# A change to a kernel

A Trainium2 kernel in Tile for eight cores. Each change is traced through the code before it is run; then its result is given, and at the end why.

## The inputs

From the reference program:

~~~python
D_MODEL = 2048
BATCH = 1
SEQ = 512
DEPTH = 2
HEAD_DIM = 128
N_MIX_HEADS = 8
GDN_QK_HEADS = 4
MIX_WIDTH = N_MIX_HEADS * HEAD_DIM
GDN_QK_WIDTH = GDN_QK_HEADS * HEAD_DIM
N_MEM = 256
MEM_HEADS = 4
MEM_WIDTH = MEM_HEADS * HEAD_DIM
CONV_WIDTH = 4
GDN_CHUNK = 64
SB_BLOCK = 128
SB_SUB = 32
PEER_HEADS = 4
PEER_NKEYS = 128
PEER_EXPERTS = PEER_NKEYS * PEER_NKEYS
PEER_QDIM = 256
PEER_HALF = PEER_QDIM // 2
PEER_HALF_TOPK = 16
PEER_TOPK = 8
PEER_BLOCK = 128
N_MIXERS = 2
N_GDN_LAYERS = (DEPTH + 1) // 2
N_SB_LAYERS = DEPTH // 2
DN_ALPHA = (2.0 * DEPTH) ** 0.25
DN_BETA = (8.0 * DEPTH) ** -0.25
LN_EPS = 1e-5
RMS_EPS = 1e-6
GDN_CONV_CH = 2 * GDN_QK_WIDTH + MIX_WIDTH
GDN_IN = 2 * GDN_QK_WIDTH + 2 * MIX_WIDTH + 2 * N_MIX_HEADS + MEM_WIDTH
SB_IN = 3 * MIX_WIDTH + MEM_WIDTH
kernel_name = 'hybrid_gdn_stickbreak_peer_deepnorm'
~~~

The reference program's inputs, by name, type and shape, before any split over the cores:

~~~text
x: bfloat16 [1, 512, 2048]
mem: bfloat16 [1, 256, 2048]
gdn_w_in: bfloat16 [1, 2048, 3600]
gdn_conv: bfloat16 [1, 4, 2048]
gdn_a_log: bfloat16 [1, 8]
gdn_dt_bias: bfloat16 [1, 8]
gdn_onorm: bfloat16 [1, 128]
sb_w_in: bfloat16 [1, 2048, 3584]
mem_w_kv: bfloat16 [2, 2048, 1024]
w_out: bfloat16 [2, 1536, 2048]
ln_mix_g: bfloat16 [2, 2048]
ln_mix_b: bfloat16 [2, 2048]
peer_w_q: bfloat16 [2, 2048, 1024]
peer_keys: bfloat16 [2, 2, 128, 128]
peer_u: bfloat16 [2, 16384, 2048]
peer_v: bfloat16 [2, 16384, 2048]
ln_ffn_g: bfloat16 [2, 2048]
ln_ffn_b: bfloat16 [2, 2048]
~~~

## The kernel

This version passes the check below. Parts that the changes do not touch are left out, as marked.

~~~python
import math
from concourse import mybir
import concourse.bass as bass
from concourse.kernels.custom_comms.mesh import tile_mesh_allgather_device, tile_mesh_alltoall_device
AX = ("core_a", "core_b", "hbm")
ALU = mybir.AluOpType
AF = mybir.ActivationFunctionType
F32 = mybir.dt.float32
BF = mybir.dt.bfloat16
U32 = mybir.dt.uint32
I32 = mybir.dt.int32
P = 128
RG = [list(range(8))]
ALPHA = 4.0 ** 0.25
NEG = -1.0e30
NSA, NSG = 11, 6
ORDER = "AAAAGGGG" "GGAAAAGG" "BBBBGGGG" "AAAAGGBB" "BBGGGGAA" "AAGGBBBB" "GGGGAAAA" "GGBBBBGG"
SCALE = 128.0 ** -0.5
def input_shard_spec():
    return {
        "mem_w_kv": (None, None, AX),
        "mem": (None, AX, None),
        "gdn_a_log": (None, AX),
        "gdn_dt_bias": (None, AX),
# ... lines 25 to 27 left out
def kernel(tc, ins, outs):
    nc = tc.nc
    with (
        tc.tile_pool(name="const", bufs=1) as cp,
        tc.tile_pool(name="work", bufs=1) as wp,
        tc.tile_pool(name="psum", bufs=8, space=bass.MemoryType.PSUM) as pp,
    ):
        emit(tc, nc, ins, outs, cp, wp, pp)
def emit(tc, nc, ins, outs, cp, wp, pp):
    X = mybir.AxisListType.X
    nc.scalar.preload_act_table_set("natural_log_exp_and_others")
    def bank(dtype=F32, shape=None):
        n = 512 if dtype == F32 else 1024
        return pp.tile(shape or [P, n], dtype, name="bank")
    def slotA(shape, dtype=BF):
        return wp.tile(shape, dtype, name="sa", bufs=NSA)
    def slotB(shape, dtype=BF):
        return wp.tile(shape, dtype, name="sb", bufs=8)
    probe0 = cp.tile([1, 32], BF, name="probe0")
    gdn_cm = tc.tile_pool(name="gdn", bufs=1)
    gp = gdn_cm.__enter__()
# ... lines 49 to 54 stand in the diff
    conv = ins["gdn_conv"]
    xt = [slotA([P, 2048]) for _ in range(4)]
    for t in range(4):
# ... lines 58 to 82 stand in the diff
        r = []
        for i in rng:
            b = slot([P, 2, 1024])
            nc.sync.dma_start(out=b[:], in_=ins["peer_w_q"][l, i * 256:(i + 1) * 256, :].rearrange("(k p) c -> p k c", p=P))
            r.append(b)
        return r
    def gconst(name, shape, dtype, pool=cp):
        return pool.tile(shape, dtype, name=name)
    trif = gconst("trif", [P, P], F32, gp)
    nc.gpsimd.memset(trif[:], 1.0)
    nc.gpsimd.affine_select(out=trif[:], in_=trif[:], pattern=[[1, P]], compare_op=ALU.is_ge, fill=0.0, base=0, channel_multiplier=-1)
    onesf = gconst("onesf", [P, P], F32, gp)
    nc.gpsimd.memset(onesf[:], 1.0)
    onesb = gconst("onesb", [P, P], BF, gp)
    nc.gpsimd.memset(onesb[:], 1.0)
    mstr = gconst("mstr", [P, P], BF)
    nc.gpsimd.memset(mstr[:], 0.0)
    nc.gpsimd.affine_select(out=mstr[:], in_=mstr[:], pattern=[[1, P]], compare_op=ALU.is_gt, fill=NEG, base=0, channel_multiplier=-1)
    minc = gconst("minc", [P, P], BF, gp)
    nc.gpsimd.memset(minc[:], 0.0)
    nc.gpsimd.affine_select(out=minc[:], in_=minc[:], pattern=[[1, P]], compare_op=ALU.is_ge, fill=NEG, base=0, channel_multiplier=-1)
    id4 = gconst("id4", [P, 2, P], BF, gp)
    for n in range(2):
        nc.gpsimd.tensor_copy(id4[:, n, :], ident[:])
    selh = gconst("selh", [32, 8, 4, 32], BF)
    nc.gpsimd.memset(selh[:], 0.0)
    nc.gpsimd.affine_select(out=selh[:], in_=selh[:], pattern=[[-4, 8], [-1, 4], [0, 32]], compare_op=ALU.not_equal, fill=1.0, base=0, channel_multiplier=1)
    ntri = gconst("ntri", [P, P], BF)
    nc.gpsimd.memset(ntri[:], -1.0)
    nc.gpsimd.affine_select(out=ntri[:], in_=ntri[:], pattern=[[-1, P]], compare_op=ALU.is_ge, fill=0.0, base=0, channel_multiplier=1)
    nones = gconst("nones", [P, P], BF)
    nc.gpsimd.memset(nones[:], -1.0)
    mul01 = gconst("mul01", [P, P], F32)
    nc.gpsimd.memset(mul01[:], 1.0)
    nc.gpsimd.affine_select(out=mul01[:], in_=mul01[:], pattern=[[1, P]], compare_op=ALU.is_gt, fill=0.0, base=0, channel_multiplier=-1)
    iota8 = gconst("iota8", [P, 8], F32)
    nc.gpsimd.iota(iota8[:], pattern=[[1, 8]], base=0, channel_multiplier=0, allow_small_or_imprecise_dtypes=True)
    epsl = gconst("epsl", [P, 4], F32)
# ... lines 121 to 179 stand in the diff
    nc.vector.tensor_tensor(out=hs32[:], in0=hs32[:], in1=ident[:, 96:128], op=ALU.add)
    hs32b = gconst("hs32b", [P, 32], BF)
    nc.vector.tensor_copy(hs32b[:], hs32[:])
    quad = gconst("quad", [P, 4, 32], F32)
# ... lines 184 to 205 stand in the diff
            nc.tensor.matmul(ps[:], lhsT=w[:, kb, :], rhs=xT[:, kb, H * 256:(H + 1) * 256], start=(kb == 0), stop=(kb == 15))
        return ps
    def silu(y, out=None):
        e = gp.tile([P, 256], F32, name="th", bufs=5)
        nc.scalar.activation(e[:], y, AF.Exp, scale=-1.0)
        nc.vector.tensor_scalar(out=e[:], in0=e[:], scalar1=1.0e18, scalar2=None, op0=ALU.min)
        nc.scalar.activation(e[:], e[:], AF.Ln, bias=epsl[:, 3:4])
        nc.scalar.activation(e[:], e[:], AF.Exp, scale=-1.0)
        out = e[:] if out is None else out
        nc.vector.tensor_tensor(out=out, in0=e[:], in1=y, op=ALU.mult)
        return out
    pbt = []
    for i in range(3):
        pb = gp.tile([P, 515], BF, name="pb%d" % i)
        nc.gpsimd.memset(pb[:, 0:3], 0.0)
        pbt.append(pb)
    def padded(ps, i, H):
        nc.scalar.copy(out=pbt[i][:, 3 + H * 256:259 + H * 256], in_=ps[:])
    def conv(i, H):
        cv = bank(F32, [P, 256])
        for tap in range(4):
            nc.tensor.matmul(cv[:], lhsT=diag[:, i * 4 + tap, :], rhs=pbt[i][:, tap + H * 256:tap + H * 256 + 256], start=(tap == 0), stop=(tap == 3))
        return cv
    def row_bcast(H, col0, mask):
        r = bank(F32, [P, 2, P])
        for m in range(2):
            n = H * 2 + m
            for i in range(3):
                nc.tensor.matmul(r[:, m, :], lhsT=parts[i][:, col0 + n:col0 + n + 1].to_broadcast([P, P]), rhs=ident[:], start=(i == 0), stop=(i == 2 and mask is None))
            if mask is not None:
                nc.tensor.matmul(r[:, m, :], lhsT=ident[:], rhs=mask[:], start=False, stop=True)
# ... lines 237 to 242 left out
    def normed(s, i, post):
        sq = gp.tile([P, 256], BF, name="ssq", bufs=2)
        nc.scalar.activation(sq[:], s, AF.Square)
        ps = bank(F32, [P, 256])
        nc.tensor.matmul(ps[:], lhsT=onesb[:], rhs=sq[:], start=True, stop=True)
        rn = gp.tile([P, 256], F32, name="th", bufs=5)
# ... lines 249 to 251 left out
        nc.vector.scalar_tensor_tensor(out=d[:].rearrange("p a b -> p (a b)"), in0=s, scalar=post, in1=rn[:], op0=ALU.mult, op1=ALU.mult)
        return d
    def gates1():
        bac = bank(F32, [P, 4, 2])
        for n in range(4):
            nc.tensor.matmul(bac[:, n, :], lhsT=ba[:, n * P:(n + 1) * P], rhs=hs32[:, bass.DynSlice(ppid, 2, step=8)], start=True, stop=True)
        nc.vector.tensor_scalar(out=yy[:, 0:4], in0=bac[:, :, 1], scalar1=alf[:, 1:2], scalar2=None, op0=ALU.add)
        nc.vector.tensor_scalar(out=yy[:, 4:8], in0=bac[:, :, 0], scalar1=-1.0, scalar2=None, op0=ALU.mult)
# ... lines 260 to 262 left out
        nc.vector.scalar_tensor_tensor(out=spc[:], in0=yy[:], scalar=0.0, in1=ga[:], op0=ALU.max, op1=ALU.add)
        nc.vector.tensor_scalar(out=gcol[:], in0=spc[:, 0:4], scalar1=negA[:], scalar2=-1.0, op0=ALU.mult, op1=ALU.mult)
    def gates2():
# ... lines 266 to 274 left out
        nc.vector.tensor_scalar(out=ngc[:], in0=gcum, scalar1=-1.0, scalar2=None, op0=ALU.mult)
        nc.gpsimd.tensor_scalar(out=ecol[:, 0, :], in0=spc[:, 4:8], scalar1=-1.0, scalar2=0.0, op0=ALU.mult, op1=ALU.add)
# ... lines 277 to 281 left out
    nc.vector.tensor_copy(alf[:], alog[:])
# ... lines 283 to 295 left out
    kmv = cp.tile([P, 2, 2, 256], BF, name="kmv")
    vmem = cp.tile([P, 2, 2, P], BF, name="vmem")
    def mem_attention(ps, l, dst):
        nh = len(dst)
        qmT = wp.tile([P, nh, P], BF, name="qmT", bufs=1)
        nc.scalar.copy(out=qmT[:], in_=ps[:])
# ... lines 302 to 307 left out
        nc.vector.tensor_scalar(out=mx[:], in0=mx[:], scalar1=-SCALE, scalar2=None, op0=ALU.mult)
# ... lines 309 to 316 left out
        for j in range(nh):
            nc.vector.tensor_scalar(out=pb[:, j, :], in0=pe[:, j, :], scalar1=sm[:, j:j + 1], scalar2=None, op0=ALU.mult)
        yield
        tq = bank(BF, [P, 2, nh, P])
        for mt in range(2):
            for j in range(nh):
                nc.tensor.transpose(tq[:, mt, j, :], pb[:, j, mt * P:(mt + 1) * P], ident[:])
        pT = wp.tile([P, 2, nh, P], BF, name="mpT", bufs=1)
        nc.scalar.copy(out=pT[:], in_=tq[:])
# ... lines 326 to 332 left out
    def f_vmem():
        ps = bank(BF, [P, 2, 2, P])
        for l in range(2):
            for mt in range(2):
                nc.tensor.transpose(ps[:, l, mt, :], kmv[:, 1, l, mt * P:(mt + 1) * P], ident[:])
        nc.scalar.copy(out=vmem[:], in_=ps[:])
    kvmine = gp.tile([P, 2, 256], BF, name="kvmine")
    kvps = {}
    def f_kv(l, c):
        if c == 0:
            kvps[l] = bank(F32, [P, 256])
        ps = kvps[l]
        for kb in range(c * 8, c * 8 + 8):
            nc.tensor.matmul(ps[:], lhsT=wkv[l][:, kb, :], rhs=memT[:, :, kb, :], start=(kb == 0), stop=(kb == 15))
        if c == 1:
            evac(1, kvmine[:, l, :], ps[:])
    def f_ag():
        kvall = gp.tile([P, 8, 2, 256], BF, name="memT")
# ... lines 351 to 354 left out
    comb0 = [wp.tile([P, 384], BF, name="comb", bufs=2) for _ in range(2)]
    class Half:
# ... lines 357 to 359 left out
        def proj(h, nm, w, a, b):
            h.ps[nm] = proj(w, h.H, h.ps.get(nm), range(a, b))
        def k1(h):
            padded(h.ps["k"], 1, h.H)
        def k2(h):
            cv = conv(1, h.H)
            h.sk = silu(cv[:])
# ... lines 367 to 370 left out
        def g1(h):
# ... lines 372 to 375 left out
            nc.vector.tensor_tensor(out=U[:], in0=h.e1[:], in1=g[:], op=ALU.mult)
            h.Ul = gp.tile([P, 7, 2, P], BF, name="Ul%d" % h.H)
            for l in range(7):
                eng = nc.vector if l < 4 else nc.gpsimd
                eng.tensor_tensor(out=h.Ul[:, l], in0=U[:], in1=lmask[:, l:l + 1, :].to_broadcast([P, 2, P]), op=ALU.mult)
        def inv_y(h, l):
            y = bank(F32, [P, 2, P])
            for m in range(2):
                nc.tensor.matmul(y[:, m, :], lhsT=h.Ul[:, l, m, :], rhs=(ident[:] if l == 0 else h.Pm[:, m, :]), start=True, stop=True)
            z = gp.tile([P, 2, P], BF, name="invz", bufs=4)
            nc.vector.scalar_tensor_tensor(out=z[:], in0=y[:], scalar=-1.0, in1=id4[:], op0=ALU.mult, op1=ALU.add)
            h.z = z
        def inv_pq(h, l):
            z = h.z
            if l == 0:
                h.Pm = z
                q0 = gp.tile([P, 2, P], BF, name="invq", bufs=4)
                nc.vector.tensor_tensor(out=q0[:], in0=id4[:], in1=h.Ul[:, 0], op=ALU.subtract)
                h.Qm = q0
                return
            if l < 6:
                pn = bank(F32, [P, 2, P])
                for m in range(2):
                    nc.tensor.matmul(pn[:, m, :], lhsT=h.Qm[:, m, :], rhs=z[:, m, :], start=True, stop=True)
                p1 = gp.tile([P, 2, P], BF, name="invp", bufs=4)
                nc.vector.tensor_copy(p1[:], pn[:])
                h.Pm = p1
            qn = bank(F32, [P, 2, P])
            for m in range(2):
                nc.tensor.matmul(qn[:, m, :], lhsT=z[:, m, :], rhs=h.Qm[:, m, :], start=True, stop=True)
            q1 = gp.tile([P, 2, P], BF, name="invq", bufs=4)
            nc.scalar.copy(out=q1[:], in_=qn[:])
            h.Qm = q1
        def q1(h):
            padded(h.ps["q"], 0, h.H)
        def q2(h):
            cv = conv(0, h.H)
            h.sq = silu(cv[:])
        def q3(h):
            h.qn = normed(h.sq, 0, SCALE)
        def v1(h):
            padded(h.ps["v"], 2, h.H)
        def v2(h):
            cv = conv(2, h.H)
            h.vh = gp.tile([P, 2, P], BF, name="vh", bufs=2)
            silu(cv[:], h.vh[:].rearrange("p a b -> p (a b)"))
        def r2(h):
            h.eqqg = gp.tile([P, 2, 2, P], F32, name="eqqg", bufs=2)
            h.KA = gp.tile([P, 2, 256], BF, name="KAh", bufs=2)
            h.VK = gp.tile([P, 2, 256], BF, name="VKh", bufs=2)
            r = row_bcast(h.H, 4, None)
            nc.scalar.activation(h.eqqg[:, 0], r[:], AF.Exp)
        def r3(h):
            h.e2 = decay(h.H, row_bcast(h.H, 4, minc))
        def bc(h, i):
            return eexp[:, i, 2 * h.H:2 * h.H + 2].unsqueeze(2).to_broadcast([P, 2, P])
        def tk(h):
            t = bank(BF, [P, 2, P])
            for m in range(2):
                nc.tensor.transpose(t[:, m, :], h.kh[:, m, :], ident[:])
            nc.vector.tensor_tensor(out=h.VK[:, :, 128:256], in0=t[:], in1=h.bc(1), op=ALU.mult)
            nc.vector.tensor_tensor(out=h.KA[:, :, 0:128], in0=t[:], in1=h.bc(2), op=ALU.mult)
        def g2(h):
            g = bank(F32, [P, 2, P])
            for m in range(2):
                nc.tensor.matmul(g[:, m, :], lhsT=h.kh[:, m, :], rhs=h.qn[:, m, :], start=True, stop=True)
            nc.gpsimd.tensor_tensor(out=h.eqqg[:, 1], in0=h.qn[:], in1=h.eqqg[:, 0], op=ALU.mult)
            nc.vector.tensor_tensor(out=h.KA[:, :, 128:256], in0=h.e2[:], in1=g[:], op=ALU.mult)
        def tv(h):
            t = bank(BF, [P, 2, P])
            for m in range(2):
                nc.tensor.transpose(t[:, m, :], h.vh[:, m, :], ident[:])
            nc.vector.tensor_tensor(out=h.VK[:, :, 0:128], in0=t[:], in1=h.bc(0), op=ALU.mult)
        def qm(h, a, b):
            if a == 0:
                h.qmp = bank(F32, [P, 1, P])
                h.ma = mem_attention(h.qmp, 0, [comb0[h.H]])
            for kb in range(a, b):
                nc.tensor.matmul(h.qmp[:, 0, :], lhsT=wqm0[:, kb, :], rhs=xT4[:, kb, h.H, bass.ds(ptp, 128)], start=(kb == 0), stop=(kb == 15))
        def mem(h):
            next(h.ma)
        def z2(h):
            h.zs = gp.tile([P, 256], F32, name="z2", bufs=2)
            silu(h.ps["z"][:], h.zs[:])
        def uw_(h):
            h.uw = gp.tile([P, 2, 256], BF, name="uwh", bufs=2)
            for m in range(2):
                ps = bank(F32, [P, 256])
                nc.tensor.matmul(ps[:], lhsT=h.Qm[:, m, :], rhs=h.VK[:, m, :], start=True, stop=True)
                evac(m, h.uw[:, m, :], ps[:])
            h.ops = [bank(F32, [P, P]) for _ in range(2)]
            h.GT = gp.tile([P, 2, P], BF, name="GT", bufs=2)
            h.AT = gp.tile([P, 2, P], BF, name="AT", bufs=2)
        def mk_x(h, m):
            n = h.H * 2 + m
            ps = bank(F32, [P, 256])
            nc.tensor.matmul(ps[:], lhsT=h.uw[:, m, 128:256], rhs=h.KA[:, m, :], start=True, stop=True)
            if n < 3:
                nc.vector.scalar_tensor_tensor(out=h.AT[:, m, :], in0=ident[:], scalar=eexp[:, 3, n:n + 1], in1=ps[:, 0:128], op0=ALU.mult, op1=ALU.subtract)
            nc.vector.tensor_tensor(out=h.GT[:, m, :], in0=h.eqqg[:, 1, m, :], in1=ps[:, 128:256], op=ALU.subtract)
        def mk_s(h, m):
            n = h.H * 2 + m
            ps = bank(F32, [P, P])
            nc.tensor.matmul(ps[:], lhsT=h.KA[:, m, 0:128], rhs=h.uw[:, m, 0:128], start=True, stop=(n == 0))
            if n > 0:
                nc.tensor.matmul(ps[:], lhsT=h.AT[:, m, :], rhs=S[n][:], start=False, stop=True)
            s_ = gp.tile([P, P], BF, name="state", bufs=3)
            nc.scalar.copy(out=s_[:], in_=ps[:])
            S[n + 1] = s_
        def mk_o(h, m):
            n = h.H * 2 + m
            nc.tensor.matmul(h.ops[m][:], lhsT=h.uw[:, m, 0:128], rhs=h.KA[:, m, 128:256], start=True, stop=(n == 0))
            if n > 0:
                nc.tensor.matmul(h.ops[m][:], lhsT=S[n][:], rhs=h.GT[:, m, :], start=False, stop=True)
        def out1(h):
            osq = gp.tile([P, 256], BF, name="ssq", bufs=2)
            h.ot = gp.tile([P, 256], F32, name="th", bufs=5)
            h.sps = bank(F32, [P, 256])
            for m in range(2):
                c = slice(m * P, (m + 1) * P)
                nc.scalar.activation(osq[:, c], h.ops[m][:], AF.Square)
                nc.vector.scalar_tensor_tensor(out=h.ot[:, c], in0=h.zs[:, c], scalar=onh, in1=h.ops[m][:], op0=ALU.mult, op1=ALU.mult)
            nc.tensor.matmul(h.sps[:], lhsT=onesb[:], rhs=osq[:], start=True, stop=True)
            rst = gp.tile([P, 256], F32, name="th", bufs=5)
            nc.scalar.activation(rst[:], h.sps[:], AF.Ln, bias=epsl[:, 1:2], scale=1.0 / 128)
            nc.scalar.activation(rst[:], rst[:], AF.Exp, scale=-0.5)
# ... lines 502 to 515 stand in the diff
    A.r1()
    A.g1()
    A.q2()
    A.inv_y(0)
    A.inv_pq(0)
# ... lines 521 to 536 stand in the diff
        A.inv_y(l)
        for f in plan[2 * l - 2]:
            f()
# ... lines 540 to 547 stand in the diff
    A.mk_s(0)
    A.mk_x(1)
    A.mk_o(0)
    B.r1()
    A.mk_o(1)
    A.mem()
    A.mem()
    A.out1()
    A.mem()
    B.g1()
    A.mem()
    keyT = cp.tile([P, 2, 2, P], BF, name="keyT")
    kps = bank(BF, [P, 4, P])
    for i in range(4):
        nc.tensor.transpose(kps[:, i, :], keys[:, i // 2, i % 2, :], ident[:])
    nc.vector.tensor_copy(keyT[:].rearrange("c l p n -> c (l p) n"), kps[:])
    st = {"n": 0, "yr": [], "nb": 1, "xTo": ("memTs", 1)}
    def own_transpose(src):
        ps = bank(BF, [P, 4, P])
        for j in range(4):
            nc.tensor.transpose(ps[:, j, :], src[:, j * P:(j + 1) * P], ident[:])
        d = st["lp"].tile([P, 4, 4, 32], BF, name=st["xTo"][0], bufs=st["xTo"][1])
        dv = d[:].rearrange("p j q t -> p j (q t)")
        nc.vector.tensor_copy(dv, ps[:])
        return d
    def ln_params(i, l):
        r = []
        for w in (i, i + 1):
            t = st["lp"].tile([P, 512], BF, name="lnp%d" % (w % 2), bufs=st["nb"])
            ps = bank()
            nc.tensor.matmul(ps[:], lhsT=selh[:, w * 2 + l].rearrange("p a b -> p (a b)"), rhs=lnp[:], start=True, stop=True)
            nc.scalar.copy(out=t[:], in_=ps[:])
# ... lines 580 to 593 stand in the diff
        mm = wp.tile([P, 2], F32, name="lnmm", bufs=2)
        nc.vector.tensor_copy(mm[:], ps[:])
        var = wp.tile([P, 1], F32, name="lnvar", bufs=2)
        nc.vector.scalar_tensor_tensor(out=var[:], in0=mm[:, 0:1], scalar=mm[:, 0:1], in1=mm[:, 1:2], op0=ALU.mult, op1=ALU.subtract)
        nc.vector.tensor_scalar(out=var[:], in0=var[:], scalar1=-1.0, scalar2=1.0e-5, op0=ALU.mult, op1=ALU.add)
        rs = wp.tile([P, 1], F32, name="lnrs", bufs=2)
        nc.gpsimd.tensor_tensor(out=rs[:], in0=var[:], in1=epsl[:, 2:3], op=ALU.pow)
        nc.vector.scalar_tensor_tensor(out=r[:], in0=r[:], scalar=mm[:, 0:1], in1=g[:], op0=ALU.subtract, op1=ALU.mult)
        yield
        xo = wp.tile([P, 512], BF, name="xres", bufs=4)
        nc.vector.scalar_tensor_tensor(out=xo[:], in0=r[:], scalar=rs[:], in1=b[:], op0=ALU.mult, op1=ALU.add)
        res.append(xo)
    def warm(n, rhs=None):
        if n == 0:
            return
# ... lines 609 to 615 stand in the diff
        yield
        yT = wp.tile([P, 8, 2, 32], BF, name="yT", bufs=2)
        for cb in range(2):
            ps = bank(F32, [P, 8, 32])
            for kb in range(12):
# ... lines 621 to 626 stand in the diff
        yield
        ys = bank()
        for j in range(4):
            for q in range(4):
                kb = q * 4 + j
                nc.tensor.matmul(ys[q * 32:(q + 1) * 32, j * P:(j + 1) * P], lhsT=yr[:, kb // 2, (kb % 2) * 32:(kb % 2) * 32 + 32], rhs=ident[:], start=True, stop=True)
        yield ys
    u_rows = ins["peer_u"][:, :, :].rearrange("l e d -> (l e) d")
    v_rows = ins["peer_v"][:, :, :].rearrange("l e d -> (l e) d")
    def peer_xd(xo):
        xd = st["lp"].tile([P, 4, 512], BF, name="xd", bufs=2)
        for q in range(4):
            ps = bank()
# ... lines 640 to 646 stand in the diff
        for kb in range(16):
# ... lines 648 to 653 stand in the diff
        tp = bank(BF, [P, 2, P])
        for j in range(2):
            nc.tensor.transpose(tp[:, j, :], qs[:, j, :], ident[:])
        yield
        qT = wp.tile([P, 2, P], BF, name="pqT", bufs=2)
        nc.vector.tensor_copy(qT[:], tp[:])
        sc = bank(F32, [P, 2, P])
        for j in range(2):
# ... lines 662 to 668 left out
        nc.vector.tensor_tensor(out=cand[:], in0=sv[:, 0, :].unsqueeze(2).to_broadcast([P, 8, 8]),
                                in1=sv[:, 1, :].unsqueeze(1).to_broadcast([P, 8, 8]), op=ALU.add)
# ... lines 671 to 680 left out
        nc.vector.tensor_scalar(out=cij[:, 0, :], in0=ci[:], scalar1=3, scalar2=None, op0=ALU.logical_shift_right)
# ... lines 682 to 685 left out
        nc.vector.tensor_tensor(out=oh[:], in0=cif[:].unsqueeze(2).to_broadcast([P, 16, 8]),
                                in1=iota8[:].unsqueeze(1).to_broadcast([P, 16, 8]), op=ALU.is_equal)
        oh4 = oh[:].rearrange("p (a b) c -> p a b c", a=2)
        nc.vector.tensor_tensor(out=oh4, in0=oh4, in1=sif[:].unsqueeze(2).to_broadcast([P, 2, 8, 8]), op=ALU.mult)
        e2 = wp.tile([P, 2, 8], F32, name="e2s", bufs=2)
        nc.vector.tensor_reduce(out=e2[:].rearrange("p a b -> p (a b)"), in_=oh[:], axis=X, op=ALU.add)
        ef = wp.tile([P, 8], F32, name="ef", bufs=2)
        nc.vector.tensor_scalar(out=ef[:], in0=e2[:, 0, :], scalar1=128.0, scalar2=float(l * 16384), op0=ALU.mult, op1=ALU.add)
        idx = wp.tile([P, 8], U32, name="idx", bufs=2)
        nc.vector.tensor_tensor(out=idx[:], in0=ef[:], in1=e2[:, 1, :], op=ALU.add)
        xd = peer_xd(xo) if rows else None
        nmx = wp.tile([P, 1], F32, name="nmx", bufs=2)
        nc.vector.tensor_scalar(out=nmx[:], in0=cv[:, 0:1], scalar1=-1.0, scalar2=None, op0=ALU.mult)
# ... lines 699 to 702 left out
        nc.vector.tensor_scalar(out=ge[:], in0=ge[:], scalar1=gs[:], scalar2=None, op0=ALU.mult)
        res.append((idx, ge, xd))
    def slotG():
        tag = ORDER[st["n"]]
        st["n"] += 1
        if tag != "G":
            return (slotA if tag == "A" else slotB)([P, 2048])
        return st["lp"].tile([P, 2048], BF, name="sg", bufs=NSG)
    def gather(rows, idx, rng):
        vs = []
        for s in rng:
            v = slotG()
            nc.gpsimd.indirect_dma_start(v[:], None, rows, bass.IndirectOffsetOnAxis(ap=idx[:, s:s + 1], axis=0))
            vs.append(v)
        return vs
    def peer_dots(us, xd, hd, ttr=(2, 5)):
        xdf = xd[:].rearrange("p a b -> p (a b)")
        for s in range(8):
            j1 = st["lp"].tile([P, 2048], BF, name="junk", bufs=2)
            if s in ttr:
                nc.vector.tensor_tensor_reduce(out=j1[:], in0=us[s][:], in1=xdf, scale=1.0, scalar=0.0, op0=ALU.mult, op1=ALU.add, accum_out=hd[:, s:s + 1])
            else:
                nc.vector.tensor_tensor(out=j1[:], in0=us[s][:], in1=xdf, op=ALU.mult)
                nc.scalar.activation(j1[:], j1[:], AF.Identity, accum_out=hd[:, s:s + 1])
            yield
    def peer_act(hd, ge):
        act = wp.tile([P, 8], F32, name="pact", bufs=2)
        nc.scalar.activation(act[:], hd[:], AF.Gelu)
        nc.vector.tensor_tensor(out=act[:], in0=act[:], in1=ge[:], op=ALU.mult)
        dg = wp.tile([P, 8, 32], BF, name="dg", bufs=2)
        nc.vector.tensor_tensor(out=dg[:], in0=hs32b[:].unsqueeze(1).to_broadcast([P, 8, 32]), in1=act[:].unsqueeze(2).to_broadcast([P, 8, 32]), op=ALU.mult)
        return dg
    def peer_sum(dg, vs):
        po = bank()
        for s in range(8):
# ... lines 738 to 744 stand in the diff
    st["lp"] = gp
    xs, rt = [], []
# ... lines 747 to 757 stand in the diff
    def ln_g():
# ... lines 759 to 805 stand in the diff
    B.mk_s(0)
    B.mk_o(0)
    B.mk_o(1)
    B.mem()
    B.out1()
    B.mem()
    B.mem()
    B.mem()
    next(oB)
    man.__exit__(None, None, None)
    gdn_cm.__exit__(None, None, None)
    with tc.tile_pool(name="late", bufs=1, reuse_waits="tile") as lp:
        st["lp"] = lp
        st["nb"] = 2
        st["xTo"] = ("xTo", 4)
        layers(tc, nc, ins, outs, dict(locals()))
def layers(tc, nc, ins, outs, env):
    (xs, oA, oB, lp, wp, slotA, bank, ppid, spid, comb0, wout0, wpq0, xown, ident, mstr, ntri, nones, epsl,
     load_cols, load_wout, load_wpq, out_proj, ln_params, layernorm, own_transpose,
     peer_route, gather, u_rows, v_rows, peer_act, peer_sum, mem_attention, peer_dots, warm, st) = [env[k] for k in (
        "xs oA oB lp wp slotA bank ppid spid comb0 wout0 wpq0 xown ident mstr ntri nones epsl "
        "load_cols load_wout load_wpq out_proj ln_params layernorm own_transpose "
        "peer_route gather u_rows v_rows peer_act peer_sum mem_attention peer_dots warm st").split()]
    w1, wsb = env["w1"], env["wsb"]
    probe = lp.tile([1, 64], BF, name="probe")
    def gate(src):
        return tc.issue_after(nc.sync.dma_start(out=probe[:, 0:32], in_=src).ins)
    ET = mybir.EngineType
    ALL = {ET.PE, ET.DVE, ET.Activation, ET.Pool}
    def run(gen, fills=()):
        for _ in gen:
            if fills:
                next(fills, None)
    ptp = (ppid % 2) * 4
    qT1 = lp.tile([P, 512], BF, name="qT1")
    kT1 = lp.tile([P, 512], BF, name="kT1")
    v1 = lp.tile([P, 4, P], BF, name="v1")
    ov = outs[0][0, :, :].rearrange("(h r t) f -> t r h f", h=2, t=32)
    def gather_x(x):
        t = own_transpose(x)
        xa = lp.tile([P, 8, 4, 4, 32], BF, name="xa", bufs=1)
        tile_mesh_allgather_device(tc, xa[:].rearrange("p r j q t -> p r (j q t)"), t[:].rearrange("p j q t -> p (j q t)"), "R p f -> S p R f", replica_groups=RG)
        return xa
    def proj1(H, xa, w):
        ps = bank(F32, [P, 8, 32])
        for kb in range(16):
            nc.tensor.matmul(ps[:], lhsT=w[:, kb, :], rhs=xa[:, :, kb % 4, kb // 4, :], start=(kb == 0), stop=(kb == 15))
        return ps[:].rearrange("p r t -> p (r t)")
    def mixer1(H, xa, comb):
# ... lines 855 to 860 left out
        for kb in range(16):
            nc.tensor.matmul(pm[:], lhsT=wqm1[:, kb, :], rhs=xa[:, bass.ds(ptp, 4), kb % 4, kb // 4, :], start=(kb == 0), stop=(kb == 15))
        ma = mem_attention(pm, 1, [comb])
        next(ma)
# ... lines 865 to 870 left out
        for j in J:
            zps[j] = bank()
            diag = j * P >= c0
            nc.tensor.matmul(zps[j][:, 0:N[j]], lhsT=kT1[:, j * P:(j + 1) * P], rhs=qT1[:, lo[j]:c0 + 256], start=True, stop=True)
            if diag:
                nc.tensor.matmul(zps[j][:, 0:128], lhsT=ident[:], rhs=mstr[:], start=False, stop=False, skip_group_check=True)
# ... lines 877 to 880 left out
        next(ma)
# ... lines 882 to 890 left out
        nc.scalar.copy(out=vT1[:], in_=pv)
        next(ma)
        next(ma)
# ... lines 894 to 906 left out
        for i in range(2):
            nc.tensor.transpose(vtp[:, i, :], vT1[:, i * P:(i + 1) * P], ident[:])
        nc.vector.tensor_copy(v1[:, 2 * H:2 * H + 2, :], vtp[:])
        next(ma)
        ops = bank(F32, [P, 256])
        for j in reversed(J):
            nc.tensor.matmul(ops[:, lo[j] - c0:256], lhsT=v1[:, j, :], rhs=att[j][:], start=(j == 0), stop=(j == J[0]))
        nc.scalar.copy(out=comb[:, 0:256], in_=ops[:])
        next(ma)
        yield
    def finish(x, H):
        for c in range(2):
            fin = wp.tile([P, 8, 256], BF, name="sa", bufs=NSA)
            tile_mesh_allgather_device(tc, fin[:], x[:, c * 256:(c + 1) * 256], "R p f -> S p R f", replica_groups=RG)
# ... lines 921 to 924 left out
        return wp.tile([P, 8], F32, name="hd", bufs=2)
    GELU, EXP = "gelu_and_others", "natural_log_exp_and_others"
    with tc.manual_schedule(engines=ALL):
        rt, x2 = env["rt"], []
        ua = env["ua"]
        gb = ln_params(0, 0)
        idx, ge, _ = rt[0]
        ua += gather(u_rows, idx, range(4, 6))
        xd = env["peer_xd"](xs[0])
        next(oB)
        gb2 = ln_params(2, 0)
        with gate(st["yr"][1][0:1, 0, 0:32]):
            wqm1 = load_cols(lp.tile([P, 16, 128], BF, name="wqm1"), w1, (spid // 2) * 128 + 3072, 128)
# ... lines 938 to 961 left out
        for _ in range(5):
            next(db)
        comb1 = [wp.tile([P, 384], BF, name="comb", bufs=2) for _ in range(2)]
        run(mixer1(0, xa, comb1[0]))
        oA = out_proj(comb1[0], wout1)
# ... lines 967 to 980 left out
        xs1, rt = [], []
        g2 = layernorm(xs[1], po, gb2, x2)
# ... lines 983 to 998 left out
        oB = out_proj(comb1[1], wout1)
# ... lines 1000 to 1002 left out
        for _ in range(4):
# ... lines 1004 to 1030 left out
~~~

## The check

Each version is built for the chip and then run in the instruction-level simulator with its race detector on. The run must end, and the outputs must be finite and agree with the reference within bounds. A version can fail by a data race, a semaphore race, a deadlock, NaN or inf, wrong values, a read of memory that it has not written, or a refusal by the build. The simulator fills memory that was never written with NaN and refuses most reads of bytes that still belong to an earlier tile. Tile gives a tile its slot at its first write; tiles of one tag take their slots in the order in which the code first writes them, while other ready work may be reordered; a deadlock over slots is found when the kernel is built.

## Change 1, to the kernel above

~~~diff
--- before.py
+++ after.py
@@ -49,6 +49,10 @@
     ident = cp.tile([P, P], BF, name="ident")
     nc.gpsimd.memset(ident[:], 0.0)
     nc.gpsimd.affine_select(out=ident[:], in_=ident[:], pattern=[[-1, P]], compare_op=ALU.not_equal, fill=1.0, base=0, channel_multiplier=1)
+    ia = gp.tile([P, P], I32, name="th", bufs=5)
+    ib = gp.tile([P, P], I32, name="th", bufs=5)
+    nc.gpsimd.iota(ia[:], pattern=[[1, P]], base=0, channel_multiplier=0)
+    nc.gpsimd.iota(ib[:], pattern=[[0, P]], base=0, channel_multiplier=1)
     x_in = ins["x"]
     win = ins["gdn_w_in"]
     w0 = win[0]
@@ -58,25 +62,25 @@
         nc.sync.dma_start(out=xt[t][:], in_=x_in[0, t * P:(t + 1) * P, :])
     spid = nc.sync.partition_id()
     sqh = spid // 2
+    wba = gp.tile([P, 16, 32], BF, name="wba")
+    nc.vector.memset(wba[:], 0.0)
+    def load_cols(b, src2d, off, ncols):
+        nc.sync.dma_start(out=b[:], in_=src2d[:, bass.ds(off, ncols)].rearrange("(k p) c -> p k c", p=P))
+        return b
+    wk_ = load_cols(slotA([P, 16, 128]), w0, sqh * 128 + 512, 128)
+    nc.sync.dma_start(out=wba[:, :, 0:16], in_=w0[:, 3072:3088].rearrange("(k p) c -> p k c", p=P))
     cw = gp.tile([13, P], BF, name="cw")
     nc.sync.dma_start(out=cw[0:4, :], in_=conv[0, :, bass.ds(sqh * 128, 128)])
     nc.sync.dma_start(out=cw[4:8, :], in_=conv[0, :, bass.ds(sqh * 128 + 512, 128)])
     nc.sync.dma_start(out=cw[8:12, :], in_=conv[0, :, bass.ds(spid * 128 + 1024, 128)])
-    wba = gp.tile([P, 16, 32], BF, name="wba")
-    nc.vector.memset(wba[:], 0.0)
-    nc.scalar.dma_start(out=wba[:, :, 0:16], in_=w0[:, 3072:3088].rearrange("(k p) c -> p k c", p=P))
-    nc.scalar.dma_start(out=cw[12:13, :], in_=ins["gdn_onorm"][0:1, :])
+    nc.sync.dma_start(out=cw[12:13, :], in_=ins["gdn_onorm"][0:1, :])
     alog = gp.tile([P, 2], BF, name="alog")
-    nc.scalar.dma_start(out=alog[:, 0:1], in_=ins["gdn_a_log"][0].partition_broadcast(P))
-    nc.scalar.dma_start(out=alog[:, 1:2], in_=ins["gdn_dt_bias"][0].partition_broadcast(P))
-    def load_cols(b, src2d, off, ncols):
-        nc.sync.dma_start(out=b[:], in_=src2d[:, bass.ds(off, ncols)].rearrange("(k p) c -> p k c", p=P))
-        return b
-    wk_ = load_cols(slotA([P, 16, 128]), w0, sqh * 128 + 512, 128)
+    nc.sync.dma_start(out=alog[:, 0:1], in_=ins["gdn_a_log"][0].partition_broadcast(P))
+    nc.sync.dma_start(out=alog[:, 1:2], in_=ins["gdn_dt_bias"][0].partition_broadcast(P))
+    memr = slotA([32, 2048])
+    nc.sync.dma_start(out=memr[:], in_=ins["mem"][0, :, :])
     wq_ = load_cols(slotA([P, 16, 128]), w0, sqh * 128, 128)
     wv_ = load_cols(slotA([P, 16, 128]), w0, spid * 128 + 1024, 128)
-    memr = slotA([32, 2048])
-    nc.scalar.dma_start(out=memr[:], in_=ins["mem"][0, :, :])
     def load_wout(l, b):
         return load_cols(b, ins["w_out"][l], spid * 256, 256)
     def load_wpq(l, rng, slot=slotB):
@@ -121,59 +125,11 @@
     nc.vector.memset(epsl[:, 1:2], 1.0e-6)
     nc.vector.memset(epsl[:, 2:3], -0.5)
     nc.vector.memset(epsl[:, 3:4], 1.0)
-    ppid = nc.tensor.partition_id()
-    def evac(i, out, in_):
-        if i % 2:
-            nc.scalar.copy(out=out, in_=in_)
-        else:
-            nc.vector.tensor_copy(out, in_)
-    man = tc.manual_schedule(engines={mybir.EngineType.PE})
-    man.__enter__()
-    xT = gp.tile([P, 16, 512], BF, name="xT")
-    for t in range(4):
-        for g in range(2):
-            ps = bank(BF, [P, 8, P])
-            for j in range(8):
-                nc.tensor.transpose(ps[:, j, :], xt[t][:, (g * 8 + j) * P:(g * 8 + j + 1) * P], ident[:])
-            evac(g if t < 3 else 0, xT[:, g * 8:(g + 1) * 8, t * P:(t + 1) * P], ps[:])
-    cps = bank(BF, [P, 13])
-    nc.tensor.transpose(cps[:], cw[:], ident[0:13, 0:13])
-    cwT = gp.tile([P, 13], F32, name="cwT")
-    nc.vector.tensor_copy(cwT[:], cps[:])
-    onh = cwT[:, 12:13]
-    diag = gp.tile([P, 12, P], BF, name="diag")
-    for i in [4, 5, 6, 7, 0, 1, 2, 3, 8, 9, 10, 11]:
-        nc.gpsimd.tensor_scalar(out=diag[:, i, :], in0=ident[:], scalar1=cwT[:, i:i + 1], scalar2=0.0, op0=ALU.mult, op1=ALU.add)
-    mps = bank(BF, [P, 16, 32])
-    for j in range(16):
-        nc.tensor.transpose(mps[:, j, :], memr[:, bass.DynSlice(j, P, step=16)], ident[0:32, 0:32])
-    memTs = gp.tile([P, 16, 32], BF, name="memTs")
-    nc.vector.tensor_copy(memTs[:], mps[:])
-    memT = gp.tile([P, 8, 16, 32], BF, name="memT")
-    tile_mesh_allgather_device(tc, memT[:].rearrange("p r k m -> p r (k m)"), memTs[:].rearrange("p k m -> p (k m)"), "R p f -> S p R f", replica_groups=RG)
-    gpid = nc.gpsimd.partition_id()
-    pr0 = nc.sync.dma_start(out=probe0[:], in_=xT[0:1, 15, 480:512])
-    with tc.issue_after(pr0.ins):
-        wkv = []
-        for l in range(2):
-            b = slotB([P, 16, P])
-            nc.sync.dma_start(out=b[:], in_=ins["mem_w_kv"][l].rearrange("(p k) c -> p k c", p=P))
-            wkv.append(b)
-        wz_ = load_cols(slotA([P, 16, 128]), w0, spid * 128 + 2048, 128)
-        wqm0 = load_cols(slotA([P, 16, P]), w0, sqh * 128 + 3088, 128)
-        wout0 = load_wout(0, wp.tile([P, 12, 256], BF, name="wout0"))
-        wpq0 = load_wpq(0, range(3))
-    xown = []
-    for H in range(2):
-        b = wp.tile([P, 512], BF, name="xres", bufs=4)
-        for q in range(4):
-            nc.sync.dma_start(out=b[q * 32:(q + 1) * 32, :], in_=x_in[0, bass.ds(spid * 32 + H * 256, 32), q * 512:(q + 1) * 512])
-        xown.append(b)
-    lnp = cp.tile([32, 512], BF, name="lnp")
-    for i, nm in enumerate(["ln_mix_g", "ln_mix_b", "ln_ffn_g", "ln_ffn_b"]):
-        nc.sync.dma_start(out=lnp[i * 8:(i + 1) * 8, :], in_=ins[nm][:, :].rearrange("l (h f) -> (l h) f", h=4))
-    keys = gp.tile([P, 2, 2, P], BF, name="keys")
-    nc.sync.dma_start(out=keys[:], in_=ins["peer_keys"][:, :, :, :].rearrange("l p n c -> n l p c"))
+    nc.vector.tensor_tensor(out=ia[:], in0=ia[:], in1=ib[:], op=ALU.bitwise_xor)
+    lmask = gconst("lmask", [P, 7, P], BF, gp)
+    for l in range(7):
+        nc.vector.tensor_scalar(out=ib[:], in0=ia[:], scalar1=l, scalar2=None, op0=ALU.logical_shift_right)
+        nc.vector.tensor_scalar(out=lmask[:, l, :], in0=ib[:], scalar1=1, scalar2=None, op0=ALU.is_equal)
     hs32 = gconst("hs32", [P, 32], F32)
     nc.vector.tensor_tensor(out=hs32[:], in0=ident[:, 0:32], in1=ident[:, 32:64], op=ALU.add)
     nc.vector.tensor_tensor(out=hs32[:], in0=hs32[:], in1=ident[:, 64:96], op=ALU.add)
@@ -184,22 +140,21 @@
     nc.vector.tensor_scalar(out=quad[:], in0=hs32[:].unsqueeze(1).to_broadcast([P, 4, 32]), scalar1=1.0 / 2048, scalar2=None, op0=ALU.mult)
     sel4 = gconst("sel4", [P, 4, 4, 32], BF)
     nc.gpsimd.tensor_copy(sel4[:], ident[:].rearrange("p (q t) -> p q t", q=4).unsqueeze(2).to_broadcast([P, 4, 4, 32]))
-    ia = gp.tile([P, P], I32, name="th", bufs=5)
-    ib = gp.tile([P, P], I32, name="th", bufs=5)
-    nc.gpsimd.iota(ia[:], pattern=[[1, P]], base=0, channel_multiplier=0)
-    nc.gpsimd.iota(ib[:], pattern=[[0, P]], base=0, channel_multiplier=1)
-    nc.vector.tensor_tensor(out=ia[:], in0=ia[:], in1=ib[:], op=ALU.bitwise_xor)
-    lmask = gconst("lmask", [P, 7, P], BF, gp)
-    for l in range(7):
-        nc.vector.tensor_scalar(out=ib[:], in0=ia[:], scalar1=l, scalar2=None, op0=ALU.logical_shift_right)
-        nc.vector.tensor_scalar(out=lmask[:, l, :], in0=ib[:], scalar1=1, scalar2=None, op0=ALU.is_equal)
-    ba_ps = bank()
-    for i in range(4):
-        for c in range(4):
-            kb = c * 4 + i
-            nc.tensor.matmul(ba_ps[c * 32:(c + 1) * 32, :], lhsT=wba[:, kb, :], rhs=xT[:, kb, :], start=(i == 0), stop=(i == 3))
-    ba = gp.tile([P, 512], F32, name="KA")
-    nc.scalar.copy(out=ba[:], in_=ba_ps[:])
+    ppid = nc.tensor.partition_id()
+    def evac(i, out, in_):
+        if i % 2:
+            nc.scalar.copy(out=out, in_=in_)
+        else:
+            nc.vector.tensor_copy(out, in_)
+    man = tc.manual_schedule(engines={mybir.EngineType.PE, mybir.EngineType.DVE, mybir.EngineType.Activation})
+    man.__enter__()
+    xT = gp.tile([P, 16, 512], BF, name="xT")
+    for t in range(4):
+        for g in range(2):
+            ps = bank(BF, [P, 8, P])
+            for j in range(8):
+                nc.tensor.transpose(ps[:, j, :], xt[t][:, (g * 8 + j) * P:(g * 8 + j + 1) * P], ident[:])
+            evac(g, xT[:, g * 8:(g + 1) * 8, t * P:(t + 1) * P], ps[:])
     def proj(w, H, ps=None, rng=range(16)):
         ps = bank(F32, [P, 256]) if ps is None else ps
         for kb in rng:
@@ -502,14 +457,68 @@
             nc.vector.tensor_tensor(out=comb0[h.H][:, 0:256], in0=h.ot[:], in1=rst[:], op=ALU.mult)
     S = [None] * 5
     A, B = Half(0), Half(1)
+    for _ in range(2):
+        wps = bank(F32, [P, 256])
+        for i in range(4):
+            nc.tensor.matmul(wps[:], lhsT=ident[:], rhs=xT[:, i, 0:256], start=True, stop=True)
+    xown = []
+    lnp = cp.tile([32, 512], BF, name="lnp")
+    keys = gp.tile([P, 2, 2, P], BF, name="keys")
+    def load_own():
+        for H in range(2):
+            b = wp.tile([P, 512], BF, name="xres", bufs=4)
+            for q in range(4):
+                nc.sync.dma_start(out=b[q * 32:(q + 1) * 32, :], in_=x_in[0, bass.ds(spid * 32 + H * 256, 32), q * 512:(q + 1) * 512])
+            xown.append(b)
+        for i, nm in enumerate(["ln_mix_g", "ln_mix_b", "ln_ffn_g", "ln_ffn_b"]):
+            nc.sync.dma_start(out=lnp[i * 8:(i + 1) * 8, :], in_=ins[nm][:, :].rearrange("l (h f) -> (l h) f", h=4))
+        nc.sync.dma_start(out=keys[:], in_=ins["peer_keys"][:, :, :, :].rearrange("l p n c -> n l p c"))
+    def load1():
+        with tc.issue_after(nc.sync.dma_start(out=probe0[:], in_=kvmine[0:1, 1, 0:32]).ins):
+            wpq0.extend(load_wpq(0, range(8)))
+        load_own()
     A.proj("k", wk_, 0, 16)
     A.k1()
+    cps = bank(BF, [P, 13])
+    nc.tensor.transpose(cps[:], cw[:], ident[0:13, 0:13])
+    cwT = gp.tile([P, 13], F32, name="cwT")
+    nc.vector.tensor_copy(cwT[:], cps[:])
+    onh = cwT[:, 12:13]
+    diag = gp.tile([P, 12, P], BF, name="diag")
+    for i in [4, 5, 6, 7, 0, 1, 2, 3, 8, 9, 10, 11]:
+        nc.gpsimd.tensor_scalar(out=diag[:, i, :], in0=ident[:], scalar1=cwT[:, i:i + 1], scalar2=0.0, op0=ALU.mult, op1=ALU.add)
+    ba_ps = bank()
+    for i in range(4):
+        for c in range(4):
+            kb = c * 4 + i
+            nc.tensor.matmul(ba_ps[c * 32:(c + 1) * 32, :], lhsT=wba[:, kb, :], rhs=xT[:, kb, :], start=(i == 0), stop=(i == 3))
+    ba = gp.tile([P, 512], F32, name="KA")
+    nc.scalar.copy(out=ba[:], in_=ba_ps[:])
+    A.k2()
     gates1()
     B.proj("k", wk_, 0, 8)
-    A.k2()
     gates2()
+    mps = bank(BF, [P, 16, 32])
+    for j in range(16):
+        nc.tensor.transpose(mps[:, j, :], memr[:, bass.DynSlice(j, P, step=16)], ident[0:32, 0:32])
+    memTs = gp.tile([P, 16, 32], BF, name="memTs")
+    nc.vector.tensor_copy(memTs[:], mps[:])
+    memT = gp.tile([P, 8, 16, 32], BF, name="memT")
+    tile_mesh_allgather_device(tc, memT[:].rearrange("p r k m -> p r (k m)"), memTs[:].rearrange("p k m -> p (k m)"), "R p f -> S p R f", replica_groups=RG)
+    gpid = nc.gpsimd.partition_id()
     B.proj("k", wk_, 8, 16)
     B.k1()
+    pr0 = nc.sync.dma_start(out=probe0[:], in_=xT[0:1, 15, 480:512])
+    with tc.issue_after(pr0.ins):
+        wkv = []
+        for l in range(2):
+            b = slotB([P, 16, P])
+            nc.sync.dma_start(out=b[:], in_=ins["mem_w_kv"][l].rearrange("(p k) c -> p k c", p=P))
+            wkv.append(b)
+        wz_ = load_cols(slotA([P, 16, 128]), w0, spid * 128 + 2048, 128)
+        wqm0 = load_cols(slotA([P, 16, P]), w0, sqh * 128 + 3088, 128)
+        wout0 = load_wout(0, wp.tile([P, 12, 256], BF, name="wout0"))
+        wpq0 = []
     A.proj("q", wq_, 0, 16)
     A.q1()
     A.k3()
@@ -521,16 +530,16 @@
     A.r2()
     plan = [
         [lambda: A.proj("v", wv_, 0, 8), A.r3],
+        [lambda: f_kv(0, 0)],
+        [lambda: f_kv(0, 1), A.q3],
+        [lambda: f_kv(1, 0)],
+        [lambda: f_kv(1, 1), f_ag],
         [lambda: A.proj("v", wv_, 8, 16), A.v1],
-        [lambda: f_kv(0, 0), A.q3],
-        [lambda: f_kv(0, 1), A.v2],
-        [lambda: f_kv(1, 0), A.tk],
-        [lambda: f_kv(1, 1), f_ag],
-        [lambda: A.proj("z", wz_, 0, 8), A.g2],
-        [A.tv, lambda: A.proj("z", wz_, 8, 16)],
-        [A.z2, lambda: A.qm(0, 16), A.mem],
-        [B.k2],
-        [lambda: B.proj("q", wq_, 0, 6)],
+        [A.tk, A.v2, load1],
+        [lambda: A.proj("z", wz_, 0, 8)],
+        [A.g2, lambda: A.proj("z", wz_, 8, 16)],
+        [A.tv, A.z2],
+        [lambda: A.qm(0, 16), A.mem, B.k2],
         [B.k3],
     ]
     for l in range(1, 7):
@@ -540,8 +549,6 @@
         A.inv_pq(l)
         for f in plan[2 * l - 1]:
             f()
-    with tc.issue_after(nc.sync.dma_start(out=probe0[:], in_=kvmine[0:1, 1, 0:32]).ins):
-        wpq0 += load_wpq(0, range(3, 6))
     A.uw_()
     f_vmem()
     A.mem()
@@ -580,14 +587,14 @@
             r.append(t)
         return r
     quadm = quad[:].rearrange("p a b -> p (a b)")
-    def layernorm(xres, y, gb, res):
+    def layernorm(xres, y, gb, res, w=4):
         g, b = gb
         r = st["lp"].tile([P, 512], F32, name="lnr_", bufs=st["nb"])
         m2 = wp.tile([P, 2], F32, name="lnm2", bufs=2)
         nc.vector.scalar_tensor_tensor(out=r[:], in0=xres[:], scalar=ALPHA, in1=y[:], op0=ALU.mult, op1=ALU.add, accum_out=m2[:, 0:1])
         scr = bank()
         nc.scalar.activation(scr[:], r[:], AF.Square, accum_out=m2[:, 1:2])
-        warm(4)
+        warm(w)
         yield
         ps = bank(F32, [P, 2])
         nc.tensor.matmul(ps[:], lhsT=quadm, rhs=m2[:], start=True, stop=True)
@@ -609,7 +616,7 @@
         ps = bank()
         for i in range(n):
             nc.tensor.matmul(ps[:], lhsT=ident[:], rhs=sel4[:].rearrange("p a b c -> p (a b c)") if rhs is None else rhs[:, 0:512], start=True, stop=True)
-    def out_proj(comb, w):
+    def out_proj(comb, w, mid=()):
         call = wp.tile([P, 8, 384], BF, name="call", bufs=2)
         tile_mesh_allgather_device(tc, call[:], comb[:], "R p f -> S p R f", replica_groups=RG)
         st["call"] = call
@@ -621,6 +628,9 @@
                 rhs = call[:, kb, 0:256] if kb < 8 else call[:, 2 * (kb - 8):2 * (kb - 8) + 2, 256:384]
                 nc.tensor.matmul(ps[:].rearrange("p a b -> p (a b)"), lhsT=w[:, kb, cb * P:(cb + 1) * P], rhs=rhs, start=(kb == 0), stop=(kb == 11))
             nc.vector.tensor_copy(yT[:, :, cb, :], ps[:])
+            if cb == 0:
+                for f in mid:
+                    f()
         yr = wp.tile([P, 8, 64], BF, name="yr", bufs=2)
         st["yr"].append(yr)
         tile_mesh_alltoall_device(tc, yr[:], yT[:].rearrange("p r c t -> p r (c t)"), replica_groups=RG)
@@ -640,7 +650,7 @@
             nc.tensor.matmul(ps[:], lhsT=sel4[:, q].rearrange("p a b -> p (a b)"), rhs=xo[:], start=True, stop=True)
             nc.scalar.copy(out=xd[:, q, :], in_=ps[:])
         return xd
-    def peer_route(xo, wpq, l, res, w=7, rows=True):
+    def peer_route(xo, wpq, l, res, w=7, rows=True, mid=()):
         warm(w)
         xTo = own_transpose(xo)
         qp = bank(F32, [P, 256])
@@ -648,6 +658,8 @@
             q, j = kb // 4, kb % 4
             for h in range(4):
                 nc.tensor.matmul(qp[h * 32:(h + 1) * 32, :], lhsT=xTo[:, j, q, :], rhs=wpq[kb // 2][:, kb % 2, h * 256:(h + 1) * 256], start=(kb == 0), stop=(kb == 15))
+            if kb % 4 == 3 and kb // 4 < len(mid):
+                mid[kb // 4]()
         yield
         qs = wp.tile([P, 2, P], BF, name="pq", bufs=2)
         nc.vector.tensor_copy(qs[:].rearrange("p a b -> p (a b)"), qp[:])
@@ -738,7 +750,7 @@
             for q in range(4):
                 nc.tensor.matmul(po[q * 32:(q + 1) * 32, :], lhsT=dg[:, s, :], rhs=vs[s][:, q * 512:(q + 1) * 512], start=(s == 0), stop=(s == 7))
         return po
-    oA, oB = out_proj(comb0[0], wout0), out_proj(comb0[1], wout0)
+    oA, oB = out_proj(comb0[0], wout0, [lambda: B.inv_y(3)]), out_proj(comb0[1], wout0)
     next(oA)
     w1 = ins["sb_w_in"][0]
     wsb = []
@@ -747,11 +759,8 @@
     def load_sb(src, rng):
         with tc.issue_after(nc.sync.dma_start(out=probe0[:], in_=src).ins):
             wsb.extend(load_cols(slotA([P, 16, 128]), w1, spid * 128 + 1024 * i, 128) for i in rng)
-    def load2():
-        with tc.issue_after(nc.sync.dma_start(out=probe0[:], in_=st["call"][0:1, 0, 0:32]).ins):
-            wpq0.extend(load_wpq(0, range(6, 8)))
     def ln_a():
-        st["lnA"] = layernorm(xown[0], next(oA), st["gb"], xs)
+        st["lnA"] = layernorm(xown[0], next(oA), st["gb"], xs, 0)
         next(st["lnA"])
     def ln_a2():
         next(st["lnA"], None)
@@ -759,47 +768,48 @@
         st["gb"] = ln_params(0, 0)
     def rt_a():
         if "rt" not in st:
-            st["rt"] = peer_route(xs[0], wpq0, 0, rt, 0, False)
+            st["rt"] = peer_route(xs[0], wpq0, 0, rt, 0, False, [lambda: B.inv_pq(6), B.tv, B.tk])
         next(st["rt"], None)
-    B.proj("q", wq_, 6, 16)
+    B.proj("q", wq_, 0, 16)
     B.q1()
     A.mk_s(1)
     B.inv_y(0)
     B.inv_pq(0)
     B.proj("v", wv_, 0, 16)
-    plan = [
-        [lambda: next(oA), load2],
-        [B.v1, lambda: load_sb(st["yr"][0][0:1, 0, 0:32], range(3))],
-        [B.q2],
-        [B.r2],
-        [ln_g],
-        [B.r3],
-        [ln_a],
-        [B.q3],
-        [ln_a2],
-        [B.v2],
-        [ln_a2, lambda: B.proj("z", wz_, 0, 6)],
-        [rt_a],
-    ]
-    for l in range(1, 7):
-        B.inv_y(l)
-        for f in plan[2 * l - 2]:
-            f()
-        B.inv_pq(l)
-        for f in plan[2 * l - 1]:
-            f()
-    rt_a()
-    B.tk()
+    B.v1()
+    B.inv_y(1)
+    B.q2()
+    B.inv_pq(1)
+    ln_g()
+    B.inv_y(2)
+    B.r2()
+    B.inv_pq(2)
+    next(oA)
+    load_sb(st["yr"][0][0:1, 0, 0:32], range(3))
+    B.inv_pq(3)
+    B.r3()
+    B.inv_y(4)
+    B.q3()
+    B.inv_pq(4)
+    B.v2()
+    ln_a()
+    B.inv_y(5)
+    B.proj("z", wz_, 0, 8)
+    ln_a2()
+    B.inv_pq(5)
+    B.proj("z", wz_, 8, 16)
+    ln_a2()
+    B.inv_y(6)
+    B.qm(0, 16)
     rt_a()
     rt_a()
+    rt_a()
+    B.g2()
+    rt_a()
     ua = gather(u_rows, rt[0][0], range(4))
-    B.tv()
-    B.g2()
-    B.proj("z", wz_, 6, 16)
+    B.mem()
     B.z2()
     B.uw_()
-    B.qm(0, 16)
-    B.mem()
     B.mem()
     B.mk_x(0)
     B.mk_x(1)
~~~

### Trace

1. Hunks in the diff's order.
 - `ia`/`ib` iotas move to the top (tag `th`, 5 slots).
 - Loads move from the scalar queue to sync and are reordered: `wk_`, `wba`, `cw`, `alog`, `memr`, `wq_`, `wv_` (tag `sa`, 11 slots).
 - `lmask` moves up. `ppid`, `evac` and `man` move down, and `manual_schedule` now covers PE, DVE and Activation. The last evacuation of `xT` changes engine.
 - The `cps`/`diag`, `ba` and `mps`/`memT` blocks, `gpid`, `pr0` and the `wkv` loads move into the A phase. Two warm banks are added.
 - `load_own`/`load1` load `wpq0` (tag `sb`, 8 slots), `xown`, `lnp`, `keys`.
 - The A plan is reordered, still for l = 1..6.
 - `layernorm(w)`, `out_proj(mid)` and `peer_route(mid)` gain parameters. `load2` goes.
 - The B plan is written out by hand.

2. `th`. The iotas write `ia`, `ib` before any other `th` tile. `gconst`, defined above `trif`, exists before `lmask`. The vector loop reads both before `A.k2` takes the third slot, so 2 of 5 are used and then free. `lmask` is read first in `g1`, far below. Nothing is read unwritten here.

3. Tag `sa` in code order: `xt` 0-3, `wk_`, `memr`, `wq_`, `wv_`, `wz_`, `wqm0` make 10. `load_sb(..., range(3))` makes 11 to 13; 12 and 13 need two free slots, and `xt[0]`, `xt[1]` were last read by the transposes. `ua = gather(u_rows, rt[0][0], range(4))` takes tag "AAAA", 14 to 17, needing four more: `xt[2]`, `xt[3]`, `wk_` (last read in `B.proj("k", wk_, 8, 16)`) and `memr` (last read in the `mps` transposes). All those reads stand earlier in the code.

4. Tag `sb`: `wkv` takes 2, then `wpq0.extend(load_wpq(0, range(8)))` takes 8, so the last two wait for `wkv`. Could that be a cycle? `load1` sits in plan entry 6; `wkv[1]` is last read by `f_kv(1, 1)` in entry 4. The leading probe DMA reads `kvmine[0:1, 1, 0:32]`, written by the evacuation of that same `f_kv(1, 1)`. Both waits point backwards.

5. Names. `load1` uses `wpq0`, bound by `wpq0 = []` before the plan runs, and `xown`, `lnp`, `keys`, bound just above it. `keys` is loaded in entry 6 and transposed into `kps` after the A phase; `lnp` is read in `ln_g`, `xown[0]` in `ln_a`. `onh`, `diag`, `ba`, `memT` are used inside functions called after their blocks. `conv = ins["gdn_conv"]` is still what the `cw` loads see, because `def conv` comes later. No printed line reads `gpid`; lines 283 to 295 and the body of `f_ag` are left out, so this stays unseen.

6. Three engines now run in code order. Does some tile need a slot whose last reader stands later in the code? On the same engine that would deadlock. PSUM has 8 slots of tag `bank`. Start: the two `wps` are written and never read, so they free at once. `B.proj("k", wk_, 0, 8)` holds one bank across `gates2` and `mps`, each printed bank there being brief. A plan: `ps["v"]` is held from entry 0 to 5, `kvps[0]` from 1 to 2, `kvps[1]` from 3 to 4; with `y`, `pn`, `qn` about five. `ps["z"]` is held from entry 7 to 9; `qmp` lives only within entry 10.

7. Banks in the B part. `ps["z"]` is held from after `B.inv_y(5)` to `B.z2`, `qmp` from `B.qm(0, 16)` to the first `B.mem()`. Inside `peer_route`, `qp` is held while `mid` opens one bank at a time: `inv_pq(6)` has l = 6, so only `qn`; then `t` of `tv`, then `t` of `tk`. That is four live, later `tp` and `sc` in place of `qp`. Below 8. `ops` are first written in `mk_o`, not in `uw_`.

8. Does a group opened inside the accumulation of `qp` disturb it? The Trainium skill's PSUM page says `first_mm` clears only the 2 KiB bank of its output; each `mid` function writes its own bank. The open sum keeps its bits.

9. A dataflow by entries: `r3` 0, `q3` 2, `f_ag` 4, `v1` 5, `tk`, `v2` 6, `g2` 8 (needs `qn`, `e2`, `eqqg`), `tv`, `z2` 9, `qm`, `mem`, `B.k2` 10, `B.k3` 11. Entry 8 runs `g2` before the second half of `z`, and `z2` follows in 9. `kh` of A is last read in `g2`, before `B.k3`. `uw_` comes after `tk` and `tv`. Twelve entries match l = 1..6.

10. `pbt[1]`: `A.k2` reads columns 0 to 258 (tap 3: 3..258); `B.k1` writes 259..514. `B.k2` reads 256..514 after it. Disjoint or ordered.

11. B chain: `inv_y(0)`, `inv_pq(0)`, 1, 1, 2, 2, then `next(oA)`, whose `mid` runs `inv_y(3)` after cb = 0; `inv_pq(3)`, 4, 4, 5, 5, `inv_y(6)`, and `inv_pq(6)` at kb = 3. `inv_y(3)` needs `Pm` of level 2, done; every `inv_pq` finds its own `z`. `tv` and `tk` come at kb = 7 and 11; `B.g2` then completes `KA` before `uw_`, and `Qm` is final there too. Tags `invz`, `invq`, `invp` have 4 slots and about two live.

12. Generators. `next(oA)`: first at creation, second before `load_sb` (so `st["yr"][0]` exists), third in `ln_a`, giving `ys`. `ln_a2` twice, so `xs[0]` exists before `rt_a`. `rt_a` is called four times before `gather`, as four calls stood before. `B.mem()` is called once after `gather` and once after `uw_`; two stood there before. `warm(0)` returns at `if n == 0`.

13. `th` under fixed order: `sk` from `k2` to `k3`, `sq` from `q2` to `q3`, plus one temporary in `silu` or `normed`; at most about three of five in printed lines. `memT`: `kvall` takes the slot in `f_ag`, after the last matmul that reads it. `memTs` is reused by `own_transpose` after the allgather.

14. Removed scalar-queue DMAs: `wba[:, :, 0:16]` on sync still follows the vector memset through Tile's own tracking of that tile. Values are computed by the same operations throughout.

15. Weighing: no fault stands. The riskiest new thing is code order on DVE and Activation with banks held across interleaved work; it closes at four or five live banks of `bufs=8`, and the `wpq0` slot waits close at `f_kv(1, 1)` standing before `load1`. What is left is in unseen lines. The version should pass.

Verdict before the run: it passes the check (chance of passing: 85 in 100).

### Result

The version passed the check.

## Why change 1 passed

A near version read memory that it had not written, or went out of bounds:

~~~text
concourse.bass_interp.WorkerFailure: Worker process crashed during simulation: 1 (exit code 1), 2 (exit code 1), 3 (exit code 1), 4 (exit code 1), 5 (exit code 1), 6 (exit code 1), 7 (exit code 1), 8 (exit code 1)
Worker 1 raised RuntimeError: Attempt to read data for psum tensor bank_954 (id: 70) accessed memory that's potentially conflicting with
- bank_872 (line 41, id: 61)
(The other workers' errors are in this exception's `raised`, and on stderr.)
~~~

From that version to this one:

~~~diff
--- before.py
+++ after.py
@@ -771,5 +771,5 @@
             st["rt"] = peer_route(xs[0], wpq0, 0, rt, 0, False, [lambda: B.inv_pq(6), B.tv, B.tk])
         next(st["rt"], None)
-    B.proj("q", wq_, 6, 16)
+    B.proj("q", wq_, 0, 16)
     B.q1()
     A.mk_s(1)
~~~

The easiest place to break was B's q projection. The change deletes `[lambda: B.proj("q", wq_, 0, 6)]` from A's plan, so the later call can no longer continue that sum. `B.proj("q", wq_, 0, 16)` keeps it right. `h.ps.get(nm)` finds nothing for q, so `proj` takes a new bank, and `start=(kb == 0)` holds on the first of 16 matmuls.

The near version differs only in this line, with 6 in place of 0. Its first matmul in the new bank is kb = 6, so no matmul of the group has `start`. `B.q1()` next reads that bank through `padded`. The versions differ in this line alone, so the refused read of `bank_954`, which conflicts with `bank_872`, belongs to this sum. The message names no reading line, so it stays open whether a matmul that adds or `padded` made the read.

The deciding rule is on the Trainium skill's PSUM page: a group whose first matmul lacks `first_mm` adds onto what is there wherever the bit is set. Blocks 0 to 5 would be missing as well, so on a chip q would be wrong (not run). In the earlier kernel the deleted plan entry supplied kb 0 to 5 in the same bank.

The trace in hindsight. The forecast was right, but no step tested the line that decides. Step 1 folds the edit into "the B plan is written out by hand", and its "The A plan is reordered" passes over the deleted entry. Step 9 walks the new A plan without setting the deleted `B.proj("q", wq_, 0, 6)` against `B.proj("q", wq_, 0, 16)`. Step 8 comes nearest: it checks that other groups do not clear open sums, not that each group has a start. Step 13's `th` count rests on printed lines only, since `k3` is left out, and step 5 leaves `gpid` open. The pass settles the slot and bank doubts of steps 3, 4, 6 and 7.

To carry over. When a change removes or moves one part of a matmul sum that is split over several calls, check for each PSUM tile that the remaining ranges cover every block and that the first matmul into the newly taken bank has `start`.
